# A change to a kernel

A Trainium2 kernel in raw Bass. Each change is traced through the code before it is run; then its result is given, and at the end why.

## The inputs

From the reference program:

~~~python
D_MODEL = 1024
BATCH = 1
SEQ = 256
DEPTH = 2
CHUNK = 64
QBLOCK = 128
HEAD_DIM = 64
N_GROUPS = 4
GROUP_HEADS = D_MODEL // (N_GROUPS * HEAD_DIM)
GROUP_WIDTH = GROUP_HEADS * HEAD_DIM
D_MIX = N_GROUPS * GROUP_WIDTH
IDX_HEADS = 8
IDX_DIM = 32
TOPK_MAX = 256
T5_BUCKETS = 32
T5_MAX_DIST = 128
Q_LORA = 192
KV_LORA = 128
MLA_NOPE = HEAD_DIM
MLA_ROPE = HEAD_DIM // 2
MLA_V = HEAD_DIM
ROPE_THETA = 10000.0
LEFT_CHUNKS = 8
MAX_REL = 256
N_EXPERTS = 64
TOP_K = 8
D_EXPERT = D_MODEL // 4
D_SHARED = D_EXPERT
ROUTED_SCALE = 2.5
ALPHA = (2 * DEPTH) ** 0.25
BETA = (8 * DEPTH) ** -0.25
LN_EPS = 1e-5
RMS_EPS = 1e-6
IN_SIZES = (3 * GROUP_WIDTH, GROUP_HEADS, 3 * GROUP_WIDTH, IDX_HEADS * IDX_DIM, IDX_DIM, IDX_HEADS,
            Q_LORA, KV_LORA, MLA_ROPE, 3 * GROUP_WIDTH)
IN_SPLITS = tuple(int(v) for v in np.cumsum(IN_SIZES)[:-1])
D_IN = sum(IN_SIZES)
kernel_name = 'hybrid_fox_dsa_mla_chunkband_moe_deepnorm'
_drawn_inputs = setup_inputs
def setup_inputs(seed: int = 0) -> dict:
    key = jax.random.key(seed)
    ks = jax.random.split(key, 20)
    def nrm(k, shape, scale):
        return jax.random.normal(k, shape, jnp.float32) * scale
    return {
        'x': nrm(ks[0], (BATCH, SEQ, D_MODEL), 1.0),
        'w_in': nrm(ks[1], (DEPTH, D_MODEL, D_IN), D_MODEL ** -0.5),
        'b_forget': jax.random.uniform(ks[2], (DEPTH, GROUP_HEADS), jnp.float32, 1.0, 4.0),
        'mla_q_norm': 1.0 + nrm(ks[3], (DEPTH, Q_LORA), 0.02),
        'mla_kv_norm': 1.0 + nrm(ks[4], (DEPTH, KV_LORA), 0.02),
        'w_mla_uq': nrm(ks[5], (DEPTH, Q_LORA, GROUP_HEADS * (MLA_NOPE + MLA_ROPE)), Q_LORA ** -0.5),
        'w_mla_ukv': nrm(ks[6], (DEPTH, KV_LORA, GROUP_HEADS * (MLA_NOPE + MLA_V)), KV_LORA ** -0.5),
        't5_rel_bias': nrm(ks[7], (T5_BUCKETS, GROUP_HEADS), 0.5),
        'chunk_rel_bias': nrm(ks[8], (DEPTH, GROUP_HEADS, 2 * MAX_REL + 1), 0.5),
        'w_out': nrm(ks[9], (DEPTH, D_MIX, D_MODEL), BETA * D_MIX ** -0.5),
        'ln1_g': 1.0 + nrm(ks[10], (DEPTH, D_MODEL), 0.02),
        'ln1_b': nrm(ks[11], (DEPTH, D_MODEL), 0.02),
        'w_router': nrm(ks[12], (DEPTH, D_MODEL, N_EXPERTS), D_MODEL ** -0.5),
        'router_bias': nrm(ks[13], (DEPTH, N_EXPERTS), 0.01),
        'w_exp_gu': nrm(ks[14], (DEPTH, N_EXPERTS, D_MODEL, 2 * D_EXPERT), D_MODEL ** -0.5),
        'w_exp_down': nrm(ks[15], (DEPTH, N_EXPERTS, D_EXPERT, D_MODEL), BETA * D_EXPERT ** -0.5),
        'w_sh_gu': nrm(ks[16], (DEPTH, D_MODEL, 2 * D_SHARED), D_MODEL ** -0.5),
        'w_sh_down': nrm(ks[17], (DEPTH, D_SHARED, D_MODEL), BETA * D_SHARED ** -0.5),
        'ln2_g': 1.0 + nrm(ks[18], (DEPTH, D_MODEL), 0.02),
        'ln2_b': nrm(ks[19], (DEPTH, D_MODEL), 0.02),
    }
def setup_inputs(seed=0):
    import zlib
    import numpy as np
    out = dict(_drawn_inputs(seed))
    spreads = {}
    factors = {'mla_q_norm': 8.0, 'mla_kv_norm': 8.0}
    for name, (base, spread) in spreads.items():
        noise = np.random.default_rng([zlib.crc32(name.encode()), seed]).standard_normal(out[name].shape)
        drawn = base * np.exp(spread * noise) if base else spread * noise
        out[name] = __import__('jax').numpy.asarray(drawn.astype(out[name].dtype))
    for name, factor in factors.items():
        out[name] = (out[name] * factor).astype(out[name].dtype)
    return out
~~~

## The kernel

This version passes the check below. Parts that the changes do not touch are left out, as marked.

~~~python
from contextlib import ExitStack
import concourse.bass as bass
from concourse import mybir
# ... lines 4 to 9 stand in the diff
P = 128
BIG = -1e30
TAKEN = -3e38
# ... lines 13 to 16 left out
def build(nc, x, w_in, b_forget, mla_q_norm, mla_kv_norm, w_mla_uq, w_mla_ukv, t5_rel_bias,
          chunk_rel_bias, w_out, ln1_g, ln1_b, w_router, router_bias, w_exp_gu, w_exp_down,
          w_sh_gu, w_sh_down, ln2_g, ln2_b, rope_tab, t5_onehot, ones_row, out):
    _, SEQ, D = x.shape
    DEPTH = w_in.shape[0]
    NE, FF = w_exp_gu.shape[1], w_exp_down.shape[2]
    NT = SEQ // P
    KC = D // P
# ... lines 25 to 46 left out
    NIN = len(UNITS)
    NOUT = D // 256
    NPRE = NIN + NOUT
    RING = 6
    SLOT_F = KC * (256 + NH)
    TOPK = 8
    NIT = NE // 4
    HALF = P // 2
    U12 = 3 * 4
    SH = 3
    NEXT = NPRE + SH
    def slot(k):
        return (k + RING - (NPRE + 3) % RING) % RING
# ... lines 60 to 64 left out
    B0, B1, A0, C10, C20, A1, C11, C21, BD, AD, C1D, C2D = range(U12)
# ... lines 66 to 70 left out
    with ctx:
        at = [nc.sbuf_base + (-nc.sbuf_base) % 64]
        def sb(name, shape, dt=F32, where=None):
            cur = at if where is None else where
            size = 4
            for n in shape[1:]:
                size *= n
            t = nc.alloc_sbuf_tensor_at(name, shape, dt, offset=cur[0])
            cur[0] += size + (-size) % 32
            return t
        def sem(name):
            return ctx.enter_context(nc.semaphore(name))
        x_tok = sb("x_tok", [P, NT, D])
# ... lines 84 to 88 left out
        ident = sb("ident", [P, P])
        causal = sb("causal", [P, SEQ])
        block = sb("block", [P, SEQ])
        head_rows = sb("head_rows", [NH, NH, P])
# ... lines 93 to 99 stand in the diff
        number = sb("number", [NE, P])
        rank_at = sb("rank_at", [NE, NE])
# ... lines 102 to 124 left out
        order = sb("order", [1, NE], I32)
        square = sb("square", [P, QL])
        t5_w = sb("t5_w", [32, NH])
        raw_r = sb("raw_r", [P, RING, SLOT_F], F32R, where=list(at))
# ... lines 129 to 131 left out
        KB8 = UNIT_F * 4
# ... lines 133 to 140 stand in the diff
        at_b_hi = sb("at_b_hi", [P, FC, P], F32R, where=mo)
        at_b_lo = sb("at_b_lo", [P, FC, P], F32R, where=mo)
# ... lines 143 to 149 stand in the diff
        row_b = sb("row_b", [P, 2, SEQ], where=mo)
        row_c = sb("row_c", [P, 2, SEQ], where=mo)
# ... lines 152 to 157 stand in the diff
        count_t = sb("count_t", [NE, SEQ], where=mo)
        key_row = sb("key_row", [NE, NE], where=mo)
# ... lines 160 to 166 stand in the diff
        w2 = [shared_base + KC * 2 * FF * 4]
        w_hi_even = sb("w_hi_even", [P, KC * 256], F32R, where=list(w2))
        w_hi_late = sb("w_hi_late", [P, 2, KC * 256], F32R, where=[shared_base + 3 * KC * 2 * FF * 4])
        x_t = sb("x_t", [P, KC, SEQ], where=w2)
# ... lines 171 to 218 left out
        sw = setup_base
# ... lines 220 to 225 stand in the diff
        consts_loaded = sem("consts_loaded")
        pool_step = sem("pool_step")
        consts_built = sem("consts_built")
        t5_ps = sem("t5_ps")
        t5_sb = sem("t5_sb")
        t5_stored = sem("t5_stored")
        t5_loaded = sem("t5_loaded")
        raw_loaded = [sem(f"raw_loaded{s}") for s in range(RING)]
        params_loaded = sem("params_loaded")
        ln2_loaded = sem("ln2_loaded")
# ... lines 236 to 238 left out
        def layer_sem(name, n, start=0):
            s = sem(name)
            PER[s], START[s] = n, start
            return s
        split_done = layer_sem("split_done", SH + 6 * NIT)
        hi_done = layer_sem("hi_done", SH + 6 * NIT)
        unit_used = layer_sem("unit_used", SH + U12 * NIT, RING)
# ... lines 246 to 291 left out
        x_t_sb = layer_sem("x_t_sb", 1)
# ... lines 293 to 301 stand in the diff
        perm_ready = layer_sem("perm_ready", 1)
        order_ps = layer_sem("order_ps", 1)
        order_ready = layer_sem("order_ready", 1)
# ... lines 305 to 320 stand in the diff
        place_b_ready = layer_sem("place_b_ready", NIT)
        place_c_ready = layer_sem("place_c_ready", NIT)
# ... lines 323 to 342 left out
        def done(layer, s, k):
            return layer * PER[s] + k + START[s]
        def unit_loaded(layer, k, extra=0):
# ... lines 346 to 372 left out
        def piece_slot(s, piece, ring=raw):
            return ring[:, s, 0:UNIT_F].rearrange("p (c n) -> p c n", c=4 if piece < 2 else FC)
        def hi_slot(n, piece):
            return w_hi[n % 3][:].rearrange("p (c n) -> p c n", c=4 if piece < 2 else FC)
# ... lines 377 to 386 left out
        def _(sp):
# ... lines 388 to 390 left out
            with sp.Fori(0, DEPTH) as layer:
                sp.lower_ap_dma(w_in_unit(layer, 7))
                for k in range(NEXT):
# ... lines 394 to 398 left out
                    if k < RING:
                        sp.wait_ge(unit_used, done(layer, unit_used, slot(k) - RING + 1))
                    else:
                        read(sp, layer, k - RING)
                    if k < NIN:
                        n = UNITS[k][1]
                        sp.dma_start(in_slot(k, n), w_in_unit(layer, k)).then_inc(raw_loaded[slot(k)], 16)
                    elif k < NPRE:
                        c0 = 256 * (k - NIN)
                        sp.dma_start(in_slot(k, 256),
                                     w_out[layer, :, c0:c0 + 256].rearrange("(c p) n -> p c n", p=P))\
                            .then_inc(raw_loaded[slot(k)], 16)
                    else:
                        u = k - NPRE
                        sp.dma_start(piece_slot(slot(k), u), expert_sources(w_sh_gu[layer], w_sh_down[layer])[u])\
                            .then_inc(raw_loaded[slot(k)], 16)
                sp.wait_ge(x_mid, done(layer, x_mid, NT))
                sp.dma_start(ln_g[:], ln2_g[layer].partition_broadcast(P)).then_inc(ln2_loaded, 16)
                sp.dma_start(ln_b[:], ln2_b[layer].partition_broadcast(P)).then_inc(ln2_loaded, 16)
                def ranked_expert(it, c):
                    return sp.value_load(order[0:1, bass.ds(it * 4 + c, 1)], min_val=0, max_val=NE - 1)
                def load_piece(it, j, expert):
# ... lines 421 to 428 stand in the diff
                sp.wait_ge(order_ready, done(layer, order_ready, 1))
                sp.sem_inc(order_turn, 1)
                expert = {}
                for j in range(RING):
                    if CLASS[j] not in expert:
                        expert[CLASS[j]] = ranked_expert(0, CLASS[j])
                    if j < 3:
                        read(sp, layer, NEXT + j - RING)
                    else:
                        sp.wait_ge(unit_used, done(layer, unit_used, j - 2))
# ... lines 439 to 454 stand in the diff
                            expert[CLASS[j]] = ranked_expert(it + 1, CLASS[j])
# ... lines 456 to 467 stand in the diff
            sp.wait_ge(x_stored, 16 * NT)
        @prog.gpsimd
        def _(pool):
            pool.memset(ident[:], 0.0).then_inc(pool_step, 1)
            pool.memset(causal[:], 0.0).then_inc(pool_step, 1)
# ... lines 473 to 479 stand in the diff
                pool.iota(slot_col[HALF * h:HALF * (h + 1), 1:2], [[0, 1]], base=1, channel_multiplier=1,
                          allow_small_or_imprecise_dtypes=True)
            pool.drain()
            pool.iota(tie_row[:], [[-1, NE]], base=NE - 1, channel_multiplier=0, allow_small_or_imprecise_dtypes=True)
            pool.iota(tie_col[:], [[0, 1]], base=NE - 1, channel_multiplier=-1, allow_small_or_imprecise_dtypes=True)
            pool.iota(number[:], [[0, P]], base=0, channel_multiplier=1, allow_small_or_imprecise_dtypes=True)
            for c, (base, step) in enumerate(((0, 1), (NIT, 1), (2 * NIT, 2), (2 * NIT + 1, 2))):
                last = pool.iota(rank_at[:].rearrange("p (i c) -> p i c", c=4)[:, :, c], [[step, NIT]], base=base,
                                 channel_multiplier=0, allow_small_or_imprecise_dtypes=True)
            last.then_inc(consts_built, 1)
            pool.wait_ge(pool_step, 4)
            pool.affine_select(out=ident[:], in_=ident[:], compare_op=ALU.not_equal, fill=1.0, base=0,
                               pattern=[[-1, P]], channel_multiplier=1).then_inc(consts_built, 1)
            pool.affine_select(out=causal[:], in_=causal[:], compare_op=ALU.is_ge, fill=BIG, base=P,
                               pattern=[[-1, SEQ]], channel_multiplier=1).then_inc(consts_built, 1)
            pool.memset(block[0:CHUNK, SEQ - CHUNK:SEQ], BIG).then_inc(consts_built, 1)
            pool.affine_select(out=head_rows[:], in_=head_rows[:], compare_op=ALU.not_equal, fill=1.0, base=0,
                               pattern=[[-1, NH], [0, P]], channel_multiplier=1).then_inc(consts_built, 1)
            with pool.Fori(0, DEPTH) as layer:
                def split_lo(k, hi_ready=w_hi_ready, before=0):
                    for half in range(2):
                        full, hi, lo = half_of(k, half)
# ... lines 502 to 505 left out
                for i in range(STEPS):
                    if i < 2:
# ... lines 508 to 511 left out
                        pool.sem_inc(out_turn, 1)
# ... lines 513 to 520 left out
                    part = slice(2 * place, 2 * place + 2), slice(t * P, (t + 1) * P)
                    pool.wait_ge(pv_sb, done(layer, pv_sb, i + 1))
                    pool.tensor_tensor(x_lo[:, part[0], part[1]], mixed_t[:, part[0], part[1]], x_hi[:, part[0], part[1]],
# ... lines 524 to 535 stand in the diff
            nc.tensor.matmul(ps[0:NH, 7, 0:HANKEL], t5_w[:], t5_hot[:], start=True, stop=True).then_inc(t5_ps, 1)
# ... lines 537 to 539 left out
            def transpose_x(layer, bank, tile_ready, before, signal):
                for t in range(NT):
                    pe.wait_ge(tile_ready, done(layer, tile_ready, before + t))
                    for b in range(4):
# ... lines 544 to 546 left out
                        if t == NT - 1:
                            last.then_inc(signal, 1)
# ... lines 549 to 568 left out
            with pe.Fori(0, DEPTH) as layer:
# ... lines 570 to 704 left out
                def dense_gate_up(f, chunks, x_part, hi, lo, first, final):
                    o = ps[:, f // 2, SEQ * (f % 2):SEQ * (f % 2 + 1)]
                    for i, c in enumerate(chunks):
                        h, l = hi[:, i, f * P:(f + 1) * P], lo[:, i, f * P:(f + 1) * P]
                        nc.tensor.matmul(o, h, x_hi[:, c, :], start=(first and i == 0), stop=False, skip_group_check=True)
# ... lines 710 to 717 stand in the diff
                        last = dense_gate_up(f, range(4 * u, 4 * u + 4), u, hi_slot(u, u), piece_slot(slot(NPRE + u), u, raw_r),
                                             f % 2 == 0 and u == 0, u == 1)
                        if f == 2 * FC - 1:
                            last.then_inc(unit_used, 1)
                def dense_down(t, hi, lo):
                    for half in range(2):
                        for c in range(FC):
                            ah, al = a_hi[:, c, t * P:(t + 1) * P], a_lo[:, c, t * P:(t + 1) * P]
                            dh, dl = hi[:, c, half * 512:(half + 1) * 512], lo[:, c, half * 512:(half + 1) * 512]
                            for lhs, rhs in ((ah, dh), (al, dh), (ah, dl)):
# ... lines 728 to 740 stand in the diff
                            last = nc.tensor.matmul(ps[:, 4 + 2 * t + half, :], place[:, t * P:(t + 1) * P],
                                                    part[:, half * 512:(half + 1) * 512], start=False, stop=False,
# ... lines 743 to 761 left out
                shared_gate_up(2)
                pe.wait_ge(perm_ready, done(layer, perm_ready, 1))
                pe.wait_ge(mask_t_sb, done(layer, mask_t_sb, 1))
                nc.tensor.matmul(ps[:, 2, 0:NE], number[:], perm[:], start=True, stop=True).then_inc(order_ps, 1)
# ... lines 766 to 790 stand in the diff
                    for u, j in enumerate((B0, B1)):
                        pe.wait_ge(xb_lo_sb, done(layer, xb_lo_sb, it * 2 + (u + 1)))
                        pe.wait_ge(split_done, cast(layer, split_done, it, j))
                        hi, lo = weights(j)
# ... lines 795 to 799 left out
                        last.then_inc(unit_used, 1)
                    def dense_piece(u, j):
                        pe.wait_ge(split_done, cast(layer, split_done, it, j))
                        hi, lo = weights(j)
# ... lines 804 to 809 stand in the diff
                        last = nc.tensor.transpose(ps[:, 2, c * P:(c + 1) * P], a_b[:, c * P:(c + 1) * P], ident[:])
                    last.then_inc(b_t_ps, 1)
                    def pair_piece(u, pair):
                        for j in pair:
                            pe.wait_ge(*piece_loaded(layer, it, j))
                        for i in range(4):
                            c = 4 * u + i
                            for h, j in enumerate(pair):
                                last = nc.tensor.matmul(ps[HALF * h:HALF * (h + 1), 3, :], xc[:, c, HALF * h:HALF * (h + 1)],
                                                        piece_slot(j % RING, u)[:, i, :], start=(c == 0), stop=(c == KC - 1))
                                if i == 3:
                                    last.then_inc(unit_used, 1)
# ... lines 822 to 827 left out
                    hi, lo = weights(BD)
# ... lines 829 to 841 left out
                    last.then_inc(unit_used, 1)
# ... lines 843 to 850 left out
                    for half in range(2):
                        for c in range(FC):
                            for h, j in enumerate((C1D, C2D)):
                                last = nc.tensor.matmul(ps[HALF * h:HALF * (h + 1), 2 + half, :], at_c[:, c, HALF * h:HALF * (h + 1)],
                                                        piece_slot(j % RING, 2)[:, c, half * 512:(half + 1) * 512],
                                                        start=(c == 0), stop=(c == FC - 1))
                                if half == 1 and c == FC - 1:
                                    last.then_inc(unit_used, 1)
# ... lines 859 to 866 stand in the diff
                        last = scatter(place_c, t)
# ... lines 868 to 875 stand in the diff
        @prog.scalar
        def _(act):
# ... lines 878 to 880 left out
            nc.scalar.copy(t5_row[:], ps[0:NH, 7, 0:HANKEL]).then_inc(t5_sb, 1)
            act.wait_ge(t5_sb, 1)
            act.dma_start(t5_dram, t5_row[:]).then_inc(t5_stored, 16)
            with act.Fori(0, DEPTH) as layer:
                def split_pre(k, halves=range(2)):
                    s, n = unit_loaded(layer, k)
                    act.wait_ge(s, n)
                    for half in halves:
                        full, hi, _ = half_of(k, half)
                        nc.scalar.copy(hi, full).then_inc(w_hi_ready, 1)
                split_pre(0)
                for b in range(4):
                    act.wait_ge(xt_ps, done(layer, xt_ps, b + 1))
                    nc.scalar.copy(x_hi[:, 2 * b:2 * b + 2, :].rearrange("p c t -> p (c t)"), ps[:, b, :]).then_inc(xt_hi_sb, 1)
# ... lines 895 to 912 left out
                def bank(j):
# ... lines 914 to 984 left out
                for i in range(STEPS + 2):
                    if i < STEPS:
# ... lines 987 to 990 left out
                        for h in range(NH):
                            last = nc.scalar.activation(probs[:, i % 2, h, 0:P * (t + 1)], logits[:, i % 2, h, 0:P * (t + 1)],
                                                        ACT.Exp, bias=neg_max[:, i % 2, h:h + 1],
                                                        accum_out=row_sum[:, i % 2, h:h + 1])
# ... lines 995 to 1022 left out
                for b in range(4):
                    act.wait_ge(xt2_ps, done(layer, xt2_ps, b + 1))
                    nc.scalar.copy(x_hi[:, 2 * b:2 * b + 2, :].rearrange("p c t -> p (c t)"), ps[:, 4 + b, :]).then_inc(x_hi_sb, 1)
# ... lines 1026 to 1038 left out
                for t in range(NT):
                    last = nc.scalar.copy(by_expert[:, 0, t * P:(t + 1) * P], ps[t * NE:(t + 1) * NE, 3, SEQ:SEQ + P])
                last.then_inc(gates_t_sb, 1)
# ... lines 1042 to 1049 stand in the diff
                act.dma_start(ranked_dram, ranked[:]).then_inc(ranked_stored, 16)
# ... lines 1051 to 1066 stand in the diff
                    act.wait_ge(b_ready, done(layer, b_ready, it))
                    nc.scalar.activation(silu_b[:], ps[:, 2, 0:FF], ACT.Silu).then_inc(silu_b_done, 1)
                    high(it, A1)
                    act.wait_ge(b_t_ps, done(layer, b_t_ps, it + 1))
                    nc.scalar.copy(at_b_hi[:].rearrange("p c s -> p (c s)"), ps[:, 2, 0:FF]).then_inc(b_t_hi_sb, 1)
                    high(it, BD)
                    act.wait_ge(unit_used, used(layer, it, A1))
                    silu_dense(it + 1)
                    high(it, AD)
                    act.wait_ge(unit_used, used(layer, it, C21))
# ... lines 1077 to 1079 left out
                    nc.scalar.copy(o_hi[:, 0:512], ps[:, 0, :]).then_inc(b_out_hi_sb, 1)
                    act.wait_ge(unit_used, used(layer, it, BD))
                    nc.scalar.copy(o_hi[:, 512:D], ps[:, 1, :]).then_inc(b_out_hi_sb, 1)
                    act.wait_ge(c_t_ps, done(layer, c_t_ps, it + 1))
                    nc.scalar.copy(at_c[:].rearrange("p c s -> p (c s)"), ps[:, 2, 0:FF]).then_inc(c_t_sb, 1)
# ... lines 1085 to 1087 left out
                    act.wait_ge(c_half_ps, done(layer, c_half_ps, it + 1))
                    nc.scalar.copy(o_hi[:, 0:512], ps[:, 2, :]).then_inc(c_out_hi_sb, 1)
# ... lines 1090 to 1099 stand in the diff
                for t in range(NT):
                    act.wait_ge(var_ready, done(layer, var_ready, 4 + t))
                    nc.scalar.activation(rstd[:, t, :], rstd[:, t, :], ACT.Sqrt).then_inc(root_ready, 1)
        @prog.vector
        def _(dve):
            nc.vector.memset(zeros[:].bitcast(F32), 0.0)
            dve.wait_ge(consts_built, 6)
            def layer_norm(layer, t, base, signal, roots):
# ... lines 1108 to 1110 left out
                dve.drain()
                for half in range(2):
                    nc.vector.bn_stats(stats[:, t, half, :], x_tok[:, t, half * 512:(half + 1) * 512])
                dve.drain()
                nc.vector.bn_aggr(mean_var[:, t, :], stats[:, t, :, :])
                dve.drain()
# ... lines 1117 to 1124 left out
            with dve.Fori(0, DEPTH) as layer:
# ... lines 1126 to 1265 left out
                dve.drain()
                nc.vector.tensor_scalar(biased[:], biased[:], TAKEN, None, ALU.is_equal).then_inc(mask_ready, 1)
                dve.drain()
# ... lines 1269 to 1271 left out
                dve.drain()
                nc.vector.tensor_scalar(key_row[:], key_row[:], key_col[:], None, ALU.is_gt)
                dve.drain()
                nc.vector.tensor_reduce(rank[:], key_row[:], AX_X, ALU.add)
                dve.drain()
                nc.vector.tensor_scalar(perm[:], rank_at[:], rank[:], None, ALU.is_equal).then_inc(perm_ready, 1)
                nc.vector.tensor_tensor(scores[:], scores[:], biased[:], ALU.mult)
                dve.drain()
                nc.vector.tensor_reduce(gate_sum[:, :, 0], scores[:], AX_X, ALU.add)
                dve.drain()
                nc.vector.reciprocal(gate_sum[:], gate_sum[:])
                dve.drain()
                for t in range(NT):
# ... lines 1285 to 1330 stand in the diff
                    return nc.vector.scalar_tensor_tensor(picked[:, col, :], row[:, 1, :], slot_col[:, col:col + 1], row[:, 0, :],
                                                          ALU.is_equal, ALU.mult, accum_out=gate[:])
                def out_lo(ready, sb_done, it, bank):
                    for half in range(2):
                        part = slice(half * 512, (half + 1) * 512)
                        dve.wait_ge(ready, done(layer, ready, it * 2 + (half + 1)))
# ... lines 1337 to 1357 stand in the diff
                    nc.vector.tensor_tensor(gated[:], up, row_a[:].unsqueeze(1).to_broadcast([P, FC, SEQ]), ALU.mult)
                    dve.drain()
# ... lines 1360 to 1367 left out
                    if not final:
                        low(it + 1, B0)
# ... lines 1370 to 1378 stand in the diff
                dve.wait_ge(ln2_loaded, (layer + 1) * 32)
# ... lines 1380 to 1394 left out
def _t5_onehot(buckets, seq, width):
# ... lines 1396 to 1398 left out
    half = buckets // 2
# ... lines 1400 to 1424 left out
~~~

## The check

Each version is built for the chip and then run in the instruction-level simulator with its race detector on. The run must end, and the outputs must be finite and agree with the reference within bounds. A version can fail by a data race, a semaphore race, a deadlock, NaN or inf, wrong values, a read of memory that it has not written, or a refusal by the build. The simulator fills memory that was never written with NaN and refuses most reads of bytes that still belong to an earlier tile.

## Change 1, to the kernel above

~~~diff
--- before.py
+++ after.py
@@ -4,6 +4,7 @@
 F32 = mybir.dt.float32
 F32R = mybir.dt.float32r
 I32 = mybir.dt.int32
+U32 = mybir.dt.uint32
 ALU = mybir.AluOpType
 ACT = mybir.ActivationFunctionType
 AX_X = mybir.AxisListType.X
@@ -93,7 +94,7 @@
         rope_cs = sb("rope_cs", [P, NT, 2, RH])
         zeros = sb("zeros", [P, P], F32R)
         ones = sb("ones", [P, NE])
-        slot_row = sb("slot_row", [P, P])
+        token_row = sb("token_row", [P, SEQ])
         slot_col = sb("slot_col", [P, 2])
         tie_row = sb("tie_row", [NE, NE])
         tie_col = sb("tie_col", [NE, 1])
@@ -133,8 +134,8 @@
         shared_end = shared_base + 12 * KB8
         w_hi = [sb(f"w_hi{i}", [P, UNIT_F], F32R, where=[shared_base + o * KB8]) for i, o in enumerate((0, 1, 3))]
         mo = [shared_base + 4 * KB8]
-        xk_hi = sb("xk_hi", [P, NT, KC, P], F32R, where=mo)
-        xk_lo = sb("xk_lo", [P, NT, KC, P], F32R, where=mo)
+        xg_b = sb("xg_b", [P, D], where=mo)
+        xg_c = sb("xg_c", [P, D], where=mo)
         xb_hi = sb("xb_hi", [P, KC, P], F32R, where=mo)
         xb_lo = sb("xb_lo", [P, KC, P], F32R, where=mo)
         xc = sb("xc", [P, KC, P], where=mo)
@@ -143,7 +144,6 @@
         at_c = sb("at_c", [P, FC, P], where=mo)
         o_hi = sb("o_hi", [P, D], F32R, where=mo)
         o_lo = sb("o_lo", [P, D], F32R, where=mo)
-        hot = sb("hot", [P, NT, SEQ], F32R, where=mo)
         place_b = sb("place_b", [P, SEQ], F32R, where=mo)
         place_c = sb("place_c", [P, SEQ], F32R, where=mo)
         row_a = sb("row_a", [P, SEQ], where=mo)
@@ -152,6 +152,10 @@
         gate_b = sb("gate_b", [P, 1], where=mo)
         gate_c = sb("gate_c", [P, 1], where=mo)
         picked = sb("picked", [P, 2, SEQ], where=mo)
+        found = sb("found", [P, 2, SEQ], where=mo)
+        token = sb("token", [P, 2], where=mo)
+        token_b = sb("token_b", [P, 1], U32, where=mo)
+        token_c = sb("token_c", [P, 1], U32, where=mo)
         ranked = sb("ranked", [NE, 2, SEQ], where=mo)
         by_expert = sb("by_expert", [NE, 2, SEQ], where=mo)
         mask_t = sb("mask_t", [NE, SEQ], where=mo)
@@ -160,7 +164,6 @@
         key_col = sb("key_col", [NE, 1], where=mo)
         rank = sb("rank", [NE, 1], where=mo)
         perm = sb("perm", [NE, NE], where=mo)
-        pos_tok = sb("pos_tok", [P, NT, NE], where=mo)
         assert mo[0] <= shared_end, (mo[0], shared_end)
         assert shared_end <= nc.sbuf_usable_end, (shared_end, nc.sbuf_usable_end)
         w = [shared_base]
@@ -220,6 +223,7 @@
         t5_hot = sb("t5_hot", [32, HANKEL], where=sw)
         t5_row = sb("t5_row", [NH, HANKEL], where=sw)
         ps = ctx.enter_context(nc.psum_tensor("ps", [P, 8, 512], F32))
+        x_rows = nc.dram_tensor("x_by_token", (SEQ, D), F32, kind="Internal").ap()
         t5_dram = nc.dram_tensor("t5_by_distance", (NH, HANKEL), F32, kind="Internal").ap()
         ranked_dram = nc.dram_tensor("gates_by_rank", (NE, 2, SEQ), F32, kind="Internal").ap()
         x_loaded = sem("x_loaded")
@@ -293,9 +297,10 @@
         router_ps = layer_sem("router_ps", 1)
         scores_ready = layer_sem("scores_ready", 1)
         gates_ready = layer_sem("gates_ready", 1)
-        xk_turn = sem("xk_turn")
+        pool_turn = sem("pool_turn")
         order_turn = sem("order_turn")
-        xk_ready = layer_sem("xk_ready", 1)
+        rank_turn = sem("rank_turn")
+        x_rows_stored = layer_sem("x_rows_stored", 16 * NT)
         mask_ready = layer_sem("mask_ready", 1)
         count_ps = layer_sem("count_ps", 1)
         mask_t_sb = layer_sem("mask_t_sb", 1)
@@ -305,16 +310,19 @@
         gates_t_ps = layer_sem("gates_t_ps", 1)
         gates_t_sb = layer_sem("gates_t_sb", 1)
         pos_ready = layer_sem("pos_ready", 1)
-        pos_tok_ps = layer_sem("pos_tok_ps", 1)
         ranked_ps = layer_sem("ranked_ps", 1)
         ranked_sb = layer_sem("ranked_sb", 1)
         ranked_stored = layer_sem("ranked_stored", 16)
         row_a_loaded = layer_sem("row_a_loaded", 16 * NIT)
         row_b_loaded = layer_sem("row_b_loaded", 16 * NIT)
         row_c_loaded = layer_sem("row_c_loaded", 32 * NIT)
-        hot_ready = layer_sem("hot_ready", NIT)
-        gather_ps = layer_sem("gather_ps", 2 * NIT)
+        token_ready = layer_sem("token_ready", NIT)
+        xg_b_loaded = layer_sem("xg_b_loaded", 16 * NIT)
+        xg_c_loaded = layer_sem("xg_c_loaded", 16 * NIT)
+        xb_ps = layer_sem("xb_ps", NIT)
+        xc_ps = layer_sem("xc_ps", NIT)
         xb_hi_sb = layer_sem("xb_hi_sb", 2 * NIT)
+        xc_sb = layer_sem("xc_sb", NIT)
         xb_lo_sb = layer_sem("xb_lo_sb", 2 * NIT)
         silu_a_done = layer_sem("silu_a_done", 1 + NIT)
         a_ready = layer_sem("a_ready", 1 + NIT, 1)
@@ -421,8 +429,9 @@
                     e = expert[CLASS[j]]
                     sp.dma_start(piece_slot(j % RING, PIECE[j]), expert_sources(w_exp_gu[layer, e], w_exp_down[layer, e])[PIECE[j]])\
                         .then_inc(raw_loaded[j % RING], 16)
-                def load_rows(it):
+                def load_row_a(it):
                     sp.dma_start(row_a[:], ranked_dram[it * 4, 0].partition_broadcast(P)).then_inc(row_a_loaded, 16)
+                def load_rows_bc(it):
                     sp.dma_start(row_b[:], ranked_dram[it * 4 + 1].partition_broadcast(P)).then_inc(row_b_loaded, 16)
                     sp.dma_start(row_c[0:HALF], ranked_dram[it * 4 + 2].partition_broadcast(HALF)).then_inc(row_c_loaded, 16)
                     sp.dma_start(row_c[HALF:P], ranked_dram[it * 4 + 3].partition_broadcast(HALF)).then_inc(row_c_loaded, 16)
@@ -439,16 +448,21 @@
                     load_piece(0, j, expert)
                     if j == A0:
                         sp.wait_ge(ranked_stored, done(layer, ranked_stored, 16))
-                        load_rows(0)
-                def second_half(it):
+                        load_rows_bc(0)
+                        load_row_a(0)
+                def second_half(it, more):
                     expert = {}
                     for j in range(RING, U12):
                         if CLASS[j] not in expert:
                             expert[CLASS[j]] = ranked_expert(it, CLASS[j])
                         sp.wait_ge(unit_used, used(layer, it, j - RING))
                         load_piece(it, j, expert)
+                        if j == C11 and more:
+                            sp.wait_ge(place_c_ready, done(layer, place_c_ready, it + 1))
+                            sp.sem_inc(order_turn, 1)
+                            load_rows_bc(it + 1)
                 with sp.Fori(0, NIT - 1) as it:
-                    second_half(it)
+                    second_half(it, True)
                     expert = {}
                     for j in range(RING):
                         if CLASS[j] not in expert:
@@ -456,12 +470,10 @@
                         sp.wait_ge(unit_used, used(layer, it, j + RING))
                         load_piece(it + 1, j, expert)
                         if j == A0:
-                            sp.wait_ge(place_c_ready, done(layer, place_c_ready, it + 1))
-                            sp.sem_inc(order_turn, 1)
                             sp.wait_ge(a_ready, done(layer, a_ready, it + 2))
                             sp.sem_inc(order_turn, 1)
-                            load_rows(it + 1)
-                second_half(NIT - 1)
+                            load_row_a(it + 1)
+                second_half(NIT - 1, False)
             sp.wait_ge(x_next, done(DEPTH, x_next, 0))
             for t in range(NT):
                 sp.dma_start(out[0, t * P:(t + 1) * P, :], x_tok[:, t, :]).then_inc(x_stored, 16)
@@ -473,7 +485,7 @@
             pool.memset(block[:], 0.0).then_inc(pool_step, 1)
             pool.memset(head_rows[:], 0.0).then_inc(pool_step, 1)
             pool.memset(ones[:], 1.0).then_inc(consts_built, 1)
-            pool.iota(slot_row[:], [[1, P]], base=1, channel_multiplier=0, allow_small_or_imprecise_dtypes=True)
+            pool.iota(token_row[:], [[1, SEQ]], base=0, channel_multiplier=0, allow_small_or_imprecise_dtypes=True)
             pool.iota(slot_col[:, 0:1], [[0, 1]], base=1, channel_multiplier=1, allow_small_or_imprecise_dtypes=True)
             for h in range(2):
                 pool.drain()
@@ -524,12 +536,17 @@
                                        ALU.subtract).then_inc(mixed_lo_sb, 1)
                 for t in range(NT):
                     pool.wait_ge(x_mid, done(layer, x_mid, t + 1))
-                    pool.sem_inc(xk_turn, 1)
-                    by_chunk = x_tok[:, t, :].rearrange("p (q c) -> p c q", c=KC)
-                    pool.tensor_copy(xk_hi[:, t], by_chunk)
-                    pool.drain()
-                    last = pool.tensor_tensor(xk_lo[:, t], by_chunk, xk_hi[:, t], ALU.subtract)
-                last.then_inc(xk_ready, 1)
+                    pool.sem_inc(pool_turn, 1)
+                    pool.dma_start(x_rows[t * P:(t + 1) * P, :], x_tok[:, t, :]).then_inc(x_rows_stored, 16)
+                pool.wait_ge(x_rows_stored, done(layer, x_rows_stored, 16 * NT))
+                pool.sem_inc(pool_turn, 1)
+                with pool.Fori(0, NIT) as it:
+                    pool.wait_ge(token_ready, done(layer, token_ready, it + 1))
+                    pool.sem_inc(pool_turn, 1)
+                    pool.indirect_dma_start(xg_b[:], None, x_rows, bass.IndirectOffsetOnAxis(ap=token_b[:, 0:1], axis=0))\
+                        .then_inc(xg_b_loaded, 16)
+                    pool.indirect_dma_start(xg_c[:], None, x_rows, bass.IndirectOffsetOnAxis(ap=token_c[:, 0:1], axis=0))\
+                        .then_inc(xg_c_loaded, 16)
         @prog.tensor
         def _(pe):
             pe.wait_ge(t5_loaded, 32)
@@ -710,8 +727,8 @@
                         nc.tensor.matmul(o, h, x_lo[:, c, :], start=False, stop=False, skip_group_check=True)
                         last = nc.tensor.matmul(o, l, x_hi[:, c, :], start=False, stop=(final and i == 3), skip_group_check=True)
                     return last
-                def shared_gate_up(f):
-                    for u in range(2):
+                def shared_gate_up(f, units=range(2)):
+                    for u in units:
                         if f == 0:
                             pe.wait_ge(split_done, done(layer, split_done, u + 1))
                             pe.wait_ge(xt2_sb, done(layer, xt2_sb, 2 * u + 2))
@@ -728,13 +745,10 @@
                                 last = nc.tensor.matmul(ps[:, 4 + 2 * t + half, :], lhs, rhs, start=False, stop=False,
                                                         skip_group_check=True)
                     return last
-                def gather(it, part, bank):
-                    for c in range(4 * part, 4 * part + 4):
-                        o = ps[:, bank + c % 4 // 2, SEQ * (c % 2):SEQ * (c % 2 + 1)]
-                        for t in range(NT):
-                            nc.tensor.matmul(o, xk_hi[:, t, c, :], hot[:, t, :], start=(t == 0), stop=False)
-                            last = nc.tensor.matmul(o, xk_lo[:, t, c, :], hot[:, t, :], start=False, stop=(t == NT - 1))
-                    last.then_inc(gather_ps, 1)
+                def gathered_t(x, bank, signal):
+                    for c in range(KC):
+                        last = nc.tensor.transpose(ps[:, bank + c // 4, P * (c % 4):P * (c % 4 + 1)], x[:, c:D:KC], ident[:])
+                    last.then_inc(signal, 1)
                 def scatter(place, t):
                     for half in range(2):
                         for part in (o_hi, o_lo):
@@ -766,25 +780,23 @@
                 pe.wait_ge(gates_ready, done(layer, gates_ready, 1))
                 nc.tensor.transpose(ps[0:NT * NE, 3, SEQ:SEQ + P], scores[:].rearrange("p t n -> p (t n)"), ident[:])\
                     .then_inc(gates_t_ps, 1)
-                shared_gate_up(3)
+                shared_gate_up(3, (0,))
                 pe.wait_ge(pos_ready, done(layer, pos_ready, 1))
                 pe.wait_ge(gates_t_sb, done(layer, gates_t_sb, 1))
                 pe.wait_ge(order_ready, done(layer, order_ready, 1))
-                for t in range(NT):
-                    last = nc.tensor.matmul(ps[:, 3, t * NE:(t + 1) * NE], by_expert[:, 1, t * P:(t + 1) * P], perm[:],
-                                            start=True, stop=True)
-                last.then_inc(pos_tok_ps, 1)
+                pe.sem_inc(rank_turn, 1)
                 nc.tensor.matmul(ps[0:NE, 2, :], perm[:], by_expert[:].rearrange("p a t -> p (a t)"), start=True, stop=True)\
                     .then_inc(ranked_ps, 1)
-                pe.wait_ge(xk_ready, done(layer, xk_ready, 1))
-                pe.wait_ge(ranked_sb, done(layer, ranked_sb, 1))
-                pe.wait_ge(hot_ready, done(layer, hot_ready, 1))
-                gather(0, 0, 2)
+                shared_gate_up(3, (1,))
                 pe.wait_ge(a_ready, done(layer, a_ready, 1))
                 pe.wait_ge(split_done, done(layer, split_done, SH))
-                dense_down(0, hi_slot(2, 2), piece_slot(slot(NPRE + 2), 2, raw_r))
-                gather(0, 1, 0)
-                dense_down(1, hi_slot(2, 2), piece_slot(slot(NPRE + 2), 2, raw_r)).then_inc(unit_used, 1)
+                for t in range(NT):
+                    last = dense_down(t, hi_slot(2, 2), piece_slot(slot(NPRE + 2), 2, raw_r))
+                last.then_inc(unit_used, 1)
+                pe.wait_ge(xg_b_loaded, done(layer, xg_b_loaded, 16))
+                gathered_t(xg_b, 2, xb_ps)
+                pe.wait_ge(xg_c_loaded, done(layer, xg_c_loaded, 16))
+                gathered_t(xg_c, 0, xc_ps)
                 def weights(j):
                     return hi_slot(CAST[j], PIECE[j]), piece_slot(j % RING, PIECE[j], raw_r)
                 def step(it, final):
@@ -804,6 +816,7 @@
                         for f in range(2 * FC):
                             last = dense_gate_up(f, range(4 * u, 4 * u + 4), u, hi, lo, f % 2 == 0 and u == 0, u == 1)
                         last.then_inc(unit_used, 1)
+                    pe.wait_ge(xc_sb, done(layer, xc_sb, it + 1))
                     dense_piece(0, A0)
                     pe.wait_ge(b_ready, done(layer, b_ready, it + 1))
                     for c in range(FC):
@@ -859,8 +872,8 @@
                         if half == 0:
                             last.then_inc(c_half_ps, 1)
                     if not final:
-                        pe.wait_ge(hot_ready, done(layer, hot_ready, it + 2))
-                        gather(it + 1, 0, 0)
+                        pe.wait_ge(xg_b_loaded, done(layer, xg_b_loaded, it * 16 + 32))
+                        gathered_t(xg_b, 0, xb_ps)
                     pe.wait_ge(place_c_ready, done(layer, place_c_ready, it + 1))
                     pe.wait_ge(c_out_sb, done(layer, c_out_sb, it * 2 + 2))
                     for t in range(NT):
@@ -868,8 +881,9 @@
                         if final:
                             last.then_inc((tile0_done, moe_done)[t], 1)
                     if not final:
-                        pe.wait_ge(xb_lo_sb, done(layer, xb_lo_sb, it * 2 + 3))
-                        gather(it + 1, 1, 0)
+                        pe.wait_ge(xb_lo_sb, done(layer, xb_lo_sb, it * 2 + 4))
+                        pe.wait_ge(xg_c_loaded, done(layer, xg_c_loaded, it * 16 + 32))
+                        gathered_t(xg_c, 0, xc_ps)
                 with pe.Fori(0, NIT - 1) as it:
                     step(it, False)
                 step(NIT - 1, True)
@@ -1042,8 +1056,6 @@
                 def silu_dense(n):
                     act.wait_ge(a_ready, done(layer, a_ready, n))
                     nc.scalar.activation(silu[:].rearrange("p c t -> p (c t)"), ps[:, 0, :], ACT.Silu).then_inc(silu_a_done, 1)
-                act.wait_ge(unit_used, done(layer, unit_used, 2))
-                silu_dense(0)
                 act.wait_ge(ranked_ps, done(layer, ranked_ps, 1))
                 nc.scalar.copy(ranked[:].rearrange("p a t -> p (a t)"), ps[0:NE, 2, :]).then_inc(ranked_sb, 1)
                 act.wait_ge(ranked_sb, done(layer, ranked_sb, 1))
@@ -1051,16 +1063,23 @@
                 def high(it, j):
                     act.wait_ge(*piece_loaded(layer, it, j))
                     nc.scalar.copy(w_hi[CAST[j] % 3][:], raw[:, j % RING, 0:UNIT_F]).then_inc(hi_done, 1)
-                def gathered(it, part, bank):
-                    act.wait_ge(gather_ps, done(layer, gather_ps, it * 2 + (part + 1)))
-                    o = ps[:, bank:bank + 2, :].rearrange("p a (c n) -> p (a c) n", c=2)
-                    nc.scalar.copy(xb_hi[:, 4 * part:4 * part + 4, :], o[:, :, 0:P])
-                    nc.scalar.copy(xc[:, 4 * part:4 * part + 4, :], o[:, :, P:2 * P]).then_inc(xb_hi_sb, 1)
-                gathered(0, 0, 2)
+                def gathered_b(it, bank):
+                    act.wait_ge(xb_ps, done(layer, xb_ps, it + 1))
+                    for half in range(2):
+                        nc.scalar.copy(xb_hi[:, 4 * half:4 * half + 4, :].rearrange("p c s -> p (c s)"), ps[:, bank + half, :])\
+                            .then_inc(xb_hi_sb, 1)
+                def gathered_c(it, bank):
+                    act.wait_ge(xc_ps, done(layer, xc_ps, it + 1))
+                    for half in range(2):
+                        last = nc.scalar.copy(xc[:, 4 * half:4 * half + 4, :].rearrange("p c s -> p (c s)"), ps[:, bank + half, :])
+                    last.then_inc(xc_sb, 1)
+                act.wait_ge(unit_used, done(layer, unit_used, 2))
+                silu_dense(0)
                 high(0, B0)
-                gathered(0, 1, 0)
                 high(0, B1)
+                gathered_b(0, 2)
                 act.wait_ge(unit_used, done(layer, unit_used, SH))
+                gathered_c(0, 0)
                 high(0, A0)
                 def step(it, final):
                     act.wait_ge(unit_used, used(layer, it, B1))
@@ -1090,10 +1109,10 @@
                     act.wait_ge(unit_used, used(layer, it, C2D))
                     nc.scalar.copy(o_hi[:, 512:D], ps[:, 3, :]).then_inc(c_out_hi_sb, 1)
                     if not final:
-                        gathered(it + 1, 0, 0)
+                        gathered_b(it + 1, 0)
                         act.wait_ge(unit_used, used(layer, it, AD))
                         high(it + 1, A0)
-                        gathered(it + 1, 1, 0)
+                        gathered_c(it + 1, 0)
                 with act.Fori(0, NIT - 1) as it:
                     step(it, False)
                 step(NIT - 1, True)
@@ -1285,46 +1304,47 @@
                     last = nc.vector.tensor_scalar(scores[:, t, :], scores[:, t, :], gate_sum[:, t, :], ROUTED_SCALE,
                                                    ALU.mult, ALU.mult)
                 last.then_inc(gates_ready, 1)
+                dve.wait_ge(order_ps, done(layer, order_ps, 1))
+                nc.vector.tensor_copy(order[:], ps[0:1, 2, 0:NE]).then_inc(order_ready, 1)
                 dve.wait_ge(mask_t_sb, done(layer, mask_t_sb, 1))
                 nc.vector.tensor_tensor_scan(count_t[:], mask_t[:], mask_t[:], 0.0, ALU.add, ALU.max)
                 dve.drain()
                 nc.vector.tensor_tensor(by_expert[:, 1, :], count_t[:], mask_t[:], ALU.mult).then_inc(pos_ready, 1)
-                dve.wait_ge(order_ps, done(layer, order_ps, 1))
-                nc.vector.tensor_copy(order[:], ps[0:1, 2, 0:NE]).then_inc(order_ready, 1)
                 shared_lo(2)
-                def hots(it):
-                    for t in range(NT):
-                        for c, (lo, n) in ((1, (0, P)), (2, (P, HALF)), (3, (P + HALF, HALF))):
-                            last = nc.vector.tensor_scalar(hot[:, t, lo:lo + n], slot_row[:, 0:n],
-                                                           pos_tok[:, t, bass.ds(it * 4 + c, 1)], None, ALU.is_equal)
-                    last.then_inc(hot_ready, 1)
+                def tokens(it):
+                    dve.wait_ge(row_b_loaded, done(layer, row_b_loaded, it * 16 + 16))
+                    dve.wait_ge(row_c_loaded, done(layer, row_c_loaded, it * 32 + 32))
+                    for i, row in enumerate((row_b, row_c)):
+                        nc.vector.scalar_tensor_tensor(found[:, i, :], row[:, 1, :], slot_col[:, i:i + 1], token_row[:],
+                                                       ALU.is_equal, ALU.mult, accum_out=token[:, i:i + 1])
+                    dve.drain()
+                    nc.vector.tensor_copy(token_b[:], token[:, 0:1])
+                    nc.vector.tensor_copy(token_c[:], token[:, 1:2]).then_inc(token_ready, 1)
                 def dense_gated(n):
                     dve.drain()
                     nc.vector.tensor_copy(a_hi[:], gated[:])
                     dve.drain()
                     nc.vector.tensor_tensor(a_lo[:], gated[:], a_hi[:], ALU.subtract).then_inc(a_ready, 1)
                 up = ps[:, 1, :].rearrange("p (c t) -> p c t", c=FC)
-                dve.wait_ge(pos_tok_ps, done(layer, pos_tok_ps, 1))
-                nc.vector.tensor_copy(pos_tok[:].rearrange("p t n -> p (t n)"), ps[:, 3, 0:NT * NE])
-                dve.drain()
-                hots(0)
                 dve.wait_ge(silu_a_done, done(layer, silu_a_done, 1))
                 nc.vector.tensor_tensor(gated[:], up, silu[:], ALU.mult)
                 dense_gated(0)
+                tokens(0)
                 def low(it, j):
                     dve.wait_ge(hi_done, cast(layer, hi_done, it, j))
                     s = j % RING
                     nc.vector.tensor_tensor(raw_r[:, s, 0:UNIT_F], raw[:, s, 0:UNIT_F], w_hi[CAST[j] % 3][:], ALU.subtract)\
                         .then_inc(split_done, 1)
-                def gathered_lo(it, part, bank):
-                    dve.wait_ge(xb_hi_sb, done(layer, xb_hi_sb, it * 2 + (part + 1)))
-                    o = ps[:, bank:bank + 2, :].rearrange("p a (c n) -> p (a c) n", c=2)[:, :, 0:P]
-                    nc.vector.tensor_tensor(xb_lo[:, 4 * part:4 * part + 4, :], o, xb_hi[:, 4 * part:4 * part + 4, :],
-                                            ALU.subtract).then_inc(xb_lo_sb, 1)
-                gathered_lo(0, 0, 2)
+                def gathered_lo(it, bank):
+                    for half in range(2):
+                        dve.wait_ge(xb_hi_sb, done(layer, xb_hi_sb, it * 2 + (half + 1)))
+                        part = xb_lo[:, 4 * half:4 * half + 4, :].rearrange("p c s -> p (c s)")
+                        nc.vector.tensor_tensor(part, ps[:, bank + half, :],
+                                                xb_hi[:, 4 * half:4 * half + 4, :].rearrange("p c s -> p (c s)"), ALU.subtract)\
+                            .then_inc(xb_lo_sb, 1)
                 low(0, B0)
-                gathered_lo(0, 1, 0)
                 low(0, B1)
+                gathered_lo(0, 2)
                 low(0, A0)
                 def places(place, row, gate, col):
                     nc.vector.tensor_scalar(place[:], row[:, 1, :], slot_col[:, col:col + 1], None, ALU.is_equal)
@@ -1337,21 +1357,20 @@
                         nc.vector.tensor_tensor(o_lo[:, part], ps[:, bank + half, :], o_hi[:, part], ALU.subtract)\
                             .then_inc(sb_done, 1)
                 def step(it, final):
-                    dve.wait_ge(row_b_loaded, done(layer, row_b_loaded, it * 16 + 16))
                     places(place_b, row_b, gate_b, 0).then_inc(place_b_ready, 1)
-                    dve.wait_ge(row_c_loaded, done(layer, row_c_loaded, it * 32 + 32))
+                    dve.wait_ge(xc_ps, done(layer, xc_ps, it + 1))
                     places(place_c, row_c, gate_c, 1).then_inc(place_c_ready, 1)
                     dve.drain()
                     dve.wait_ge(silu_b_done, done(layer, silu_b_done, it + 1))
                     dve.wait_ge(b_t_ps, done(layer, b_t_ps, it))
                     nc.vector.scalar_tensor_tensor(a_b[:], silu_b[:], gate_b[:], ps[:, 2, FF:2 * FF], ALU.mult, ALU.mult)\
                         .then_inc(b_ready, 1)
-                    if not final:
-                        hots(it + 1)
                     low(it, A1)
                     dve.wait_ge(b_t_hi_sb, done(layer, b_t_hi_sb, it + 1))
                     nc.vector.tensor_tensor(at_b_lo[:].rearrange("p c s -> p (c s)"), ps[:, 2, 0:FF],
                                             at_b_hi[:].rearrange("p c s -> p (c s)"), ALU.subtract).then_inc(b_t_sb, 1)
+                    if not final:
+                        tokens(it + 1)
                     low(it, BD)
                     dve.wait_ge(row_a_loaded, done(layer, row_a_loaded, it * 16 + 16))
                     dve.wait_ge(unit_used, used(layer, it, A1))
@@ -1370,9 +1389,8 @@
                         low(it + 1, B1)
                     out_lo(c_out_hi_sb, c_out_sb, it, 2)
                     if not final:
-                        gathered_lo(it + 1, 0, 0)
+                        gathered_lo(it + 1, 0)
                         low(it + 1, A0)
-                        gathered_lo(it + 1, 1, 0)
                 with dve.Fori(0, NIT - 1) as it:
                     step(it, False)
                 step(NIT - 1, True)
~~~

### Trace

1. Hunks in order.
- `U32` is added. `token_row` [P,256] replaces `slot_row` [P,128].
- The `mo` region drops `xk_hi`, `xk_lo`, `hot` and `pos_tok`. It gains `xg_b`, `xg_c`, `found`, `token`, `token_b` and `token_c`.
- New DRAM tensor `x_rows`. New semaphores: `pool_turn`, `rank_turn`, `x_rows_stored`, `token_ready`, `xg_b_loaded`, `xg_c_loaded`, `xb_ps`, `xc_ps`, `xc_sb`.
- SP: row loads split into `load_row_a` and `load_rows_bc`, the latter moved to `j == C11`.
- Pool: stores x by token, then issues two indirect gathers per trip.
- PE: `gathered_t` replaces `gather` (banks 2,3 and 0,1), the `pos_tok` matmuls go, and shared piece 3 is split in two.
- ACT: `gathered_b`, `gathered_c`, and `silu_dense(0)` after the ranked copy.
- DVE: `tokens` replaces `hots`; `gathered_lo` works by halves; `places` loses its row waits and gains `xc_ps`.

2. Are token indices right? `found = (row[:,1,:] == slot_col) * token_row`, summed into `token`. Positions count from 1 (`count_t * mask_t`), and `slot_col` is 1..128 in column 0 and 1..64 per half in column 1. An occupied slot has one match, so the sum is its token, 0..255, exact in fp32. An empty slot yields 0, which is in bounds; its `place` row is all zero. `token_row` is an iota on Pool ahead of the increments DVE awaits with `dve.wait_ge(consts_built, 6)`. The `dve.drain()` stands between the accumulators and the casts to U32. Nothing is off here.

3. Is `x_rows` complete before a gather? Pool waits `x_mid` per tile, issues two DMAs of 16 each, then waits `done(layer, x_rows_stored, 16 * NT)` = 32, the full count. The Trainium skill's DMA page requires such a completion wait, since one queue does not order two DMAs. The next layer's stores come after its `x_mid`, behind the previous layer's final PE scatters, themselves behind `xg_c_loaded`. Closed by these waits. Whether a hidden line rewrites `x_tok` in between is not printed; the LN2 section follows the MoE.

4. Layout of the gathered x. The old view was `"p (q c) -> p c q"`, so chunk c held columns 8q+c. `x[:, c:D:KC]` picks the same 128 columns. Transposes land at bank + c//4, columns 128*(c%4): four fill a 512-word bank. `xb_hi[:, 4*half:4*half+4]` reads bank+half, matching. `xc` slots 0..63 and 64..127 match `HALF * h`. Operands are fp32 SBUF into fp32 PSUM with `ident`. The start flag clears bits, not data, by the Trainium skill's PSUM page, so packed transposes keep each other's values.

5. Can Pool overwrite `xg_b` or `xg_c` while PE reads? Gather it+1 needs `token_ready` it+2, which DVE raises in `tokens(it + 1)` within step(it). By then DVE has passed `gathered_lo(it)` (ACT's `xb_hi_sb`, behind `xb_ps`) and `dve.wait_ge(xc_ps, done(layer, xc_ps, it + 1))`. Both transposes of trip it are complete, and so are both gathers that read `token_b` and `token_c`. For it=0, 7 and 14 the chain is the same; the last trip makes no new tokens. Loop counts: 1+15 = 16 token signals, 16 Pool trips, 16 each of `xb_ps`, `xc_ps`, `xc_sb`, and 32 each of `xb_hi_sb` and `xb_lo_sb`. They equal the declared totals.

6. `row_b` and `row_c` reuse. SP now loads trip it+1 after `place_c_ready` it+1, raised by the last reader in `places`; the earlier reader `tokens(it)` precedes it on DVE. `places` has no row wait of its own in step(it), but `tokens(it)` waited `it*16+16` and `it*32+32` earlier on the same queue. `row_c` has two DMAs and the wait demands both full counts. `row_a` keeps its `a_ready` it+2 guard.

7. `place_b` and `place_c` reuse, with the old row wait gone. PE's `scatter(place_c)` follows `gathered_t(xg_b)` but precedes `gathered_t(xg_c)`, so only `xc_ps` proves it finished; DVE waits exactly that before writing `place_c`. The `place_b` scatter is in unprinted PE lines, but it must precede `c_out` overwriting the shared `o_hi`, which ACT does before `gathered_b`. DVE reaches the next `places(place_b)` after `xb_hi_sb`, hence after that scatter.

8. PSUM banks on the first trip. Bank 2 held the order (PE waits `order_ready`), then the ranked matmul, copied by ACT. `gathered_t(xg_b, 2)` waits `xg_b_loaded`, which descends from `ranked_stored`. Banks 0,1 are free after `a_ready` 1, waited before `dense_down`. B0 writes bank 2 after `xb_lo_sb` 1, when ACT and DVE have left bank 2; bank 3 is first needed after B1's wait for 2. A0 writes banks 0,1 after `xc_sb` it+1.

9. PSUM in the loop. `gathered_t(xg_b, 0)` uses the banks the old `gather(it+1, 0, 0)` used; DVE's reads of the b output in `out_lo` must finish before the hidden scatter of `o_lo`. `gathered_t(xg_c, 0)` waits `xb_lo_sb` it*2+4, both halves, so ACT and DVE are out. DVE reads each half only after ACT's copy of it, so the two never share a bank.

10. Deadlock? In step(it), DVE's `tokens(it + 1)` waits rows from SP. SP needs `used(layer, it, B0)` and `place_c_ready` it+1, both met earlier, and has loaded only C11 beyond the first six pieces. BD, AD and the rest follow, needed by DVE's later `low(it, BD)`. PE waits `xg_b_loaded` late in the step. ACT runs `gathered_b`, waits AD, casts A0, then `gathered_c`; PE's xc transposes do not need A0. No cycle.

11. Prologue order. DVE copies `order` before count work; PE issued `order_ps` after `perm_ready` and `mask_t_sb` only. PE's ranked matmul waits `pos_ready`, `gates_t_sb` and `order_ready`, none depending on `silu_dense(0)`. ACT then copies ranked and waits `unit_used` 2, supplied by `shared_gate_up(3, (1,))`, which needs nothing from ACT's later lines. Bank 1's open group is untouched by bank 2's start flag. SP loads rows at A0, before its wait for `unit_used`.

12. Space and aliases. `mo` shrinks by about 8 KiB, so its assert holds. `token_row` adds 512 bytes ahead of `shared_base`; the total against `sbuf_usable_end` cannot be formed. Shifted `mo` buffers may meet attention buffers, but all are written after `x_mid` and the router. `x_tok` to DRAM from Pool and indirect DMA from Pool are legal by the Trainium skill's DMA page.

13. Weighing. No fault was found. The riskiest new access is the gather into `xg_c` against PE's transpose, and the unguarded-looking `places`; both close on `dve.wait_ge(xc_ps, ...)`. Residual doubt lies in unprinted lines and the 512 bytes. The forecast is a pass.

Verdict before the run: it passes the check (chance of passing: 84 in 100).

### Result

The version passed the check. It also gave the right result on a Trainium2 chip.

## Why change 1 passed

A near version failed with a data race:

~~~text
RaceCondition: Single-core race (core 0)
WRITE(place_c_107) without proper synchronization with prior op READ(place_c_107) which is PE instruction #1393, but this WRITE is only synchronized with PE instructions through #1389.
Prior Instruction I-2960 :  PE Matmult out=[dt.float32@ps_set+2560:[[4096, 128], [1, 512]]] in=[dt.float32r@o_lo_105_set+512:[[1024, 128], [1, 512]], dt.float32r@place_c_107_set:[[256, 128], [1, 128]]] start_tensor_calc=False stop_tensor_calc=False tile_size=(128, 128) tile_position=(0, 0) 
[cut]
~~~

From that version to this one:

~~~diff
--- before.py
+++ after.py
@@ -1359,4 +1359,5 @@
                 def step(it, final):
                     places(place_b, row_b, gate_b, 0).then_inc(place_b_ready, 1)
+                    dve.wait_ge(xc_ps, done(layer, xc_ps, it + 1))
                     places(place_c, row_c, gate_c, 1).then_inc(place_c_ready, 1)
                     dve.drain()
~~~

The weakest place is the reuse of `place_c`. PE reads it in `scatter(place_c, t)` at the end of trip it-1, and DVE rewrites it in `places(place_c, row_c, gate_c, 1)` of trip it. The new `gathered_lo` reads only the xb banks, and their transposes are issued before that scatter, so its waits prove nothing about it. Before the change, DVE was held by `gathered_lo(it + 1, 1, 0)`, whose gather PE issued after the scatter.

`dve.wait_ge(xc_ps, done(layer, xc_ps, it + 1))` replaces that. `gathered_t(xg_c, 0, xc_ps)` follows the scatter on PE, and the Trainium skill's tensor engine page says matmuls start and complete in program order, so the increment covers the scatter's reads.

The near version differs only by this wait. Its message names a write of `place_c_107` against PE #1393, ordered only through #1389. The read has `o_lo` at +512 and output at 2560 = 5*512, bank 5: the scatter's t=0, half 1, `o_lo` part. That is the fourth matmul of `scatter(place_c, 0)`, so #1389 is likely the last `xg_b` transpose.

The deciding rule comes from the code and message: the write needs a wait reaching past the last read. The near version on a chip: not run.

The trace in hindsight. Step 7 decided it: the `place_c` scatter lies between the two transpose groups, so `xc_ps` is what proves it finished before the write; the near version's message confirms this. Recounted: 1+15 = 16 signals for NIT = 64/4; the `mo` buffers lose 18944 bytes and gain 10336, a drop of 8608, so "about 8 KiB" stands.

Steps 7 (the `place_b` scatter), 8 (B0's bank), 9 (the `out_lo` reads) and 12 (aliases) lean partly on left-out lines. The pass settles the aliasing and the 512-byte growth for this build, and the hidden `x_tok` writes of step 3 for the simulated run; the chip gave the right result too.

To carry over. When a change takes a consumer off one engine, check which buffer reuse its old wait also protected, and whether a remaining wait reaches past the last read in the other engine's queue.
